# A change to a kernel

A Trainium2 kernel in Tile for eight cores. Each change is traced through the code before it is run; then its result is given, and at the end why.

## The inputs

From the reference program:

~~~python
D_MODEL = 1024
BATCH = 1
SEQ = 512
DEPTH = 1
HEAD_DIM = 64
A_HEADS = 8
A_KV = 2
A_GROUP = A_HEADS // A_KV
A_WINDOW = 128
B_HEADS = 8
B_KV = 2
B_GROUP = B_HEADS // B_KV
CMP_LEN = 32
CMP_STRIDE = 16
CMP_HIDDEN = 256
SLC_LEN = 64
SLC_TOPK = 16
B_WINDOW = 512
Q_BLOCK = 128
REL_BUCKETS = 32
REL_MAX_EXACT = 16
REL_MAX_DIST = 128
PEER_HEADS = 8
PEER_KEYS = 128
PEER_EXPERTS = PEER_KEYS * PEER_KEYS
PEER_QDIM = 256
PEER_HALF = PEER_QDIM // 2
PEER_TOPK = 16
PEER_CHUNK = 128
PLE_DIM = 256
EPS = 1e-6
A_QW = A_HEADS * HEAD_DIM
A_KVW = A_KV * HEAD_DIM
B_QW = B_HEADS * HEAD_DIM
B_KVW = B_KV * HEAD_DIM
IN_SPLIT_SIZES = (A_QW, A_KVW, A_KVW, B_QW, B_KVW, B_KVW, B_KVW, B_KVW, B_KVW, B_KVW, 3 * B_HEADS, 2 * D_MODEL)
IN_COLS = sum(IN_SPLIT_SIZES)
kernel_name = "hybrid_swa_nsa_peer_block"
_drawn_inputs = setup_float32
def setup_float32(seed: int = 0) -> dict:
    key = jax.random.key(0)
    ks = jax.random.split(key, 32)
    f32 = jnp.float32
    def nrm(k, shape, scale):
        return jax.random.normal(k, shape, f32) * scale
    L, D = DEPTH, D_MODEL
    return {
        'x': nrm(ks[0], (BATCH, SEQ, D), 1.0),
        'p': nrm(ks[1], (DEPTH, BATCH, SEQ, PLE_DIM), 1.0),
        'g_mix': 1.0 + nrm(ks[2], (L, D), 0.05),
        'w_in': nrm(ks[3], (L, D, IN_COLS), D ** -0.5),
        'a_sink': nrm(ks[4], (L, A_KV, A_GROUP), 0.5),
        'rel_bias': nrm(ks[5], (REL_BUCKETS, A_HEADS + B_HEADS), 0.5),
        'cmp_pos': nrm(ks[6], (L, CMP_LEN, HEAD_DIM), 0.1),
        'cmp_k_w1': nrm(ks[7], (L, CMP_LEN * HEAD_DIM, CMP_HIDDEN), (CMP_LEN * HEAD_DIM) ** -0.5),
        'cmp_k_w2': nrm(ks[8], (L, CMP_HIDDEN, HEAD_DIM), CMP_HIDDEN ** -0.5),
        'cmp_v_w1': nrm(ks[9], (L, CMP_LEN * HEAD_DIM, CMP_HIDDEN), (CMP_LEN * HEAD_DIM) ** -0.5),
        'cmp_v_w2': nrm(ks[10], (L, CMP_HIDDEN, HEAD_DIM), CMP_HIDDEN ** -0.5),
        'w_up_a': nrm(ks[11], (L, A_QW, D), A_QW ** -0.5),
        'w_up_b': nrm(ks[12], (L, B_QW, D), B_QW ** -0.5),
        'w_o': nrm(ks[13], (L, D, D), D ** -0.5),
        'g_ffn': 1.0 + nrm(ks[14], (L, D), 0.05),
        'peer_wq': nrm(ks[15], (L, D, PEER_HEADS * PEER_QDIM), D ** -0.5),
        'peer_k1': nrm(ks[16], (L, PEER_KEYS, PEER_HALF), PEER_HALF ** -0.5),
        'peer_k2': nrm(ks[17], (L, PEER_KEYS, PEER_HALF), PEER_HALF ** -0.5),
        'peer_u': nrm(ks[18], (L, PEER_EXPERTS, D), D ** -0.5),
        'peer_v': nrm(ks[19], (L, PEER_EXPERTS, D), 0.5),
        'g_ple': 1.0 + nrm(ks[20], (L, D), 0.05),
        'w_ple_gate': nrm(ks[21], (L, D, D), D ** -0.5),
        'w_ple': nrm(ks[22], (L, PLE_DIM, D), PLE_DIM ** -0.5),
        'g_final': 1.0 + nrm(ks[23], (D,), 0.05),
    }
def setup_float32(seed=0):
    import zlib
    import numpy as np
    out = dict(_drawn_inputs(seed))
    spreads = {}
    factors = {'a_sink': 6.374, 'g_ple': 6.548}
    for name, (base, spread) in spreads.items():
        noise = np.random.default_rng([zlib.crc32(name.encode()), seed]).standard_normal(out[name].shape)
        drawn = base * np.exp(spread * noise) if base else spread * noise
        out[name] = __import__('jax').numpy.asarray(drawn.astype(out[name].dtype))
    for name, factor in factors.items():
        out[name] = (out[name] * factor).astype(out[name].dtype)
    return out
def setup_inputs():
    return {k: jnp.asarray(v).astype(jnp.bfloat16) for k, v in setup_float32(0).items()}
~~~

## The kernel

This version passes the check below. Parts that the changes do not touch are left out, as marked.

~~~python
import numpy as np
import ml_dtypes
import concourse.bass as bass
import concourse.tile as tile
from concourse import mybir
from concourse.kernels.custom_comms.mesh import tile_mesh_einops_device
F32 = mybir.dt.float32
BF = mybir.dt.bfloat16
FH = mybir.dt.float16
I32 = mybir.dt.int32
ACT = mybir.ActivationFunctionType
ALU = mybir.AluOpType
AX = mybir.AxisListType
CORES = ("core_a", "core_b", "hbm")
GROUPS = [list(range(8))]
NEG = -1.0e30
# ... lines 17 to 29 left out
def _bias_select():
    sel = np.zeros((33, 2, 384), np.float32)
    for m in range(384):
        d = 255 - m
        if d >= 0:
            b = _bucket_of(d)
            sel[b, 0, m] = 1.0
            if d < 128:
                sel[b, 1, m] = 1.0
            else:
                sel[32, 1, m] = NEG
        else:
            sel[32, 0, m] = NEG
            sel[32, 1, m] = NEG
    return sel.astype(ml_dtypes.bfloat16)
def kernel(tc, ins, outs):
    nc = tc.nc
    out = outs[0]
    pid = nc.partition_id()
    grp = nc.snap(pid // 4, min_val=0, max_val=1)
    x = ins["x"][0]
# ... lines 51 to 61 stand in the diff
        def tp_tile(shape, name, dt=BF):
# ... lines 63 to 78 stand in the diff
        wcol(192, grp * 64 + 1536, 64)
# ... lines 80 to 108 stand in the diff
        def preload(func):
            nc.scalar.activation(junk[:], eps[:], func)
        preload(ACT.Sqrt)
        ident = con.tile([128, 128], BF, name="ident")
# ... lines 113 to 157 stand in the diff
        xo = con.tile([64, 1024], BF, name="xo", tag="c_d")
# ... lines 159 to 192 stand in the diff
            nc.scalar.activation(rstd[:, n:n + 1], ssq[:, n:n + 1], ACT.Sqrt, bias=eps[:], scale=1.0 / 1024)
# ... lines 194 to 204 stand in the diff
            for c in range(8):
                nc.tensor.matmul(pz[:], lhsT=wz[:, c, c0:c0 + m], rhs=hT[:, c, :], start=(c == 0), stop=(c == 7))
            return pz
        qT = con.tile([128, 512], FH, name="qT", tag="c_a")
        kT = con.tile([128, 512], FH, name="kT", tag="c_e")
        kwT = con.tile([128, 512], FH, name="kwT", tag="c_f")
        pz = proj(0, 128)
# ... lines 212 to 217 stand in the diff
                v = src.rearrange("d (b l2) -> d b l2", l2=2)[:, :, l2]
                for lh in range(2):
                    vv = v[:, lh * 8:lh * 8 + 31 * 8].rearrange("d (b l) -> d l b", l=8)
                    nc.vector.tensor_tensor(
                        out=cin[l2 * 64:(l2 + 1) * 64, j, lh * 8:(lh + 1) * 8, :], in0=vv,
                        in1=posT[:, lh * 8:(lh + 1) * 8, l2:l2 + 1].to_broadcast((64, 8, 31)), op=ALU.add)
        pz = proj(256, 128)
        nc.scalar.copy(kwT[64:128, :], pz[64:128, :])
# ... lines 226 to 228 left out
        vnat = con.tile([128, 4, 192], FH, name="vnat", tag="c_i")
        eg = con.tile([128, 4, 3], F32, name="eg")
        osn = con.tile([128, 8, 64], FH, name="osn")
        PTc = con.tile([31, 4, 128], FH, name="PTc")
        vc = con.tile([31, 64], FH, name="vc")
        kcT = con.tile([128, 31], FH, name="kcT")
# ... lines 235 to 239 left out
        def scores(i):
            nk, k0, na = geo(i)
            qs = slice(i * 128, (i + 1) * 128)
            mx = wk.tile([128, 3], F32, name=f"mx{i}", tag="mx")
            den = wk.tile([128, 3], F32, name=f"den{i}", tag="den")
            P = Pt[i] = wk.tile([128, 1288], FH, name=f"P{i}", tag="P")
            st_[i] = den
            jobs = (
                (0, 0, nk, bB[:, 512 - nk:512], qT[64:128, qs], kT[64:128, 0:nk], nk),
                (1, nk, nk, bB[:, 512 - nk:512], qT[64:128, qs], kwT[64:128, 0:nk], nk),
                (2, 2 * nk, na + 1, bA[:, 256 - na:257], qT[0:64, qs], kT[0:64, k0:nk], na),
            )
            for b, o, w, bias, q_, k_, kn in jobs:
                s_ = mm_tile([128, w], f"s{i}_{b}")
                nc.tensor.matmul(s_[:], lhsT=ident[:], rhs=bias, start=True, stop=False, skip_group_check=True)
                nc.tensor.matmul(s_[:, 0:kn], lhsT=q_, rhs=k_, start=False, stop=True, skip_group_check=True)
                nc.vector.tensor_reduce(mx[:, b:b + 1], s_[:], axis=AX.X, op=ALU.max, negate=True)
                nc.scalar.activation(P[:, o:o + w], s_[:], ACT.Exp, bias=mx[:, b:b + 1], accum_out=den[:, b:b + 1])
        def scale_p(i):
            nk, k0, na = geo(i)
            den, P = st_[i], Pt[i]
            nc.vector.tensor_mul(den[:, 0:2], den[:, 0:2], eg[:, i, 1:3])
            nc.vector.reciprocal(den[:], den[:])
            for b, o, w in ((0, 0, nk), (1, nk, nk), (2, 2 * nk, na)):
                nc.vector.tensor_scalar_mul(P[:, o:o + w], P[:, o:o + w], den[:, b:b + 1])
        def trans(i):
            nk, k0, na = geo(i)
            nb = (2 * nk + na) // 128
            P = Pt[i]
            PT = PTt[i] = wk.tile([128, 10, 128], FH, name=f"PT{i}", tag="PT")
            for b0 in range(0, nb, 8):
                n_ = min(8, nb - b0)
                pt = tp_tile([128, n_, 128], f"pt{i}_{b0}", FH)
                for b in range(n_):
                    nc.tensor.transpose(pt[:, b, :], P[:, (b0 + b) * 128:(b0 + b + 1) * 128], idh[:])
                h_ = max(n_ // 2, 1)
                nc.vector.tensor_copy(PT[:, b0:b0 + h_, :], pt[:, 0:h_, :])
                if n_ > h_:
                    nc.scalar.copy(PT[:, b0 + h_:b0 + n_, :], pt[:, h_:n_, :])
        def pv_(i):
            nk, k0, na = geo(i)
            PT, n = PTt[i], i + 1
            ops = sm_tile([128, 128], f"ops{i}")
            for kb in range(n):
                nc.tensor.matmul(ops[64:128, :], lhsT=vnat[:, kb, 64:128], rhs=PT[:, kb, :], start=(kb == 0), stop=False)
                nc.tensor.matmul(ops[64:128, :], lhsT=vnat[:, kb, 128:192], rhs=PT[:, n + kb, :], start=False, stop=False)
            nc.tensor.matmul(ops[64:128, :], lhsT=vc[:], rhs=PTc[:, i, :], start=False, stop=True)
            for kb in range(na // 128):
                nc.tensor.matmul(ops[0:64, :], lhsT=vnat[:, k0 // 128 + kb, 0:64], rhs=PT[:, 2 * n + kb, :],
                                 start=(kb == 0), stop=(kb == na // 128 - 1))
# ... lines 290 to 296 stand in the diff
            nc.scalar.copy(vnat[:, n, :], pv[:, 0:192])
            nc.scalar.activation(eg[:, n, :], pv[:, 192:216].rearrange("p (j h) -> p j h", h=8)[:, :, bass.ds(pid, 1)],
# ... lines 299 to 310 stand in the diff
        nc.vector.tensor_mul(h2_[:], hv[:], hv[:])
# ... lines 312 to 322 stand in the diff
        nc.scalar.mul(kcT[64:128, :], kcps[64:128, :], 0.5)
        vcps = sm_tile([31, 64], "vcps")
# ... lines 325 to 332 stand in the diff
                             stop=(i == 3), skip_group_check=True)
        mxc = con.tile([128, 4], F32, name="mxc")
        dnc = con.tile([128, 4], F32, name="dnc")
        pcf = con.tile([128, 4, 32], F32, name="pcf")
        pch = con.tile([128, 4, 32], FH, name="pch")
# ... lines 338 to 386 stand in the diff
        kkT = con.tile([128, 2, 128], BF, name="kkT")
        nc.vector.tensor_copy(kkT[:], kkps[:])
        pps = tp_tile([128, 2, 64], "pps")
        for j in range(2):
# ... lines 391 to 398 stand in the diff
            ya = mm_tile([128, 4, 64], f"ya{h}")
            yb = sm_tile([128, 4, 64], f"yb{h}")
# ... lines 401 to 407 stand in the diff
                    nc.tensor.matmul(yb[:, c, :], lhsT=wup[64:128, r, cc], rhs=orc[64:128, r, :], start=(r == 0), stop=(r == 7))
            mixa = wk.tile([128, 4, 64], F32, name="mixa", tag="k2", bufs=4)
            mixb = wk.tile([128, 4, 64], F32, name="mixb", tag="k2", bufs=4)
# ... lines 411 to 416 stand in the diff
            for k in range(8):
                nc.tensor.matmul(x2p[:, c, :], lhsT=wo[:, k, c * 128:(c + 1) * 128], rhs=mix[:, k, :],
                                 start=False, stop=(k == 7))
        def b3(ap2):
            return ap2.unsqueeze(1).to_broadcast((128, 8, 64))
        def gb(g, n=8):
            return g.unsqueeze(2).to_broadcast((128, n, 64))
        x2T = con.tile([128, 8, 64], F32, name="x2T")
        h2T = con.tile([128, 8, 64], FH, name="h2T")
        sq = wk.tile([128, 8, 64], BF, name="sq", tag="k2", bufs=4)
# ... lines 427 to 432 stand in the diff
        rs = wk.tile([128, 64], F32, name="rs")
        nc.scalar.activation(rs[:], st[:], ACT.Sqrt, bias=eps[:], scale=1.0 / 1024)
        nc.vector.reciprocal(rs[:], rs[:])
# ... lines 436 to 454 stand in the diff
                    g4 = 2 * q4 + g2
                    nc.tensor.matmul(sps[:, f, g2, :], lhsT=pq[:, f, 2 * g4:2 * g4 + 2, :].rearrange("p a t -> p (a t)"),
                                     rhs=kkT[:, f, :], start=True, stop=True)
            sp = wk.tile([128, 4, 128], F32, name=f"sp{q4}", tag="k2", bufs=4)
            nc.vector.scalar_tensor_tensor(out=sp[:].bitcast(I32), in0=sps[:].rearrange("p f g n -> p (f g) n").bitcast(I32), scalar=-128,
                                           in1=iota_i[:].unsqueeze(1).to_broadcast((128, 4, 128)),
                                           op0=ALU.bitwise_and, op1=ALU.bitwise_or)
            sp2 = wk.tile([128, 4, 128], F32, name=f"sp2{q4}", tag="k2", bufs=4)
            vs = [V[:, f, 2 * q4 + g2, :] for f in range(2) for g2 in range(2)]
            for n in range(4):
                nc.vector.max(out=vs[n][:, 0:8], in_=sp[:, n, :])
            for n in range(4):
# ... lines 467 to 481 stand in the diff
        cand = con.tile([128, 4, 54], F32, name="cand", tag="c_g")
        pay = con.tile([128, 4, 54], I32, name="pay", tag="c_h0")
        o = 0
        for a0, a1, nb in ((0, 1, 16), (1, 2, 8), (2, 4, 5), (4, 8, 3), (8, 16, 1)):
            na = a1 - a0
            shp = (128, 4, na, nb)
            for dst, src, op in ((cand, V, ALU.add), (pay, Ix, ALU.bitwise_or)):
                nc.vector.tensor_tensor(
                    out=dst[:, :, o:o + na * nb].rearrange("p g (a b) -> p g a b", b=nb),
                    in0=src[:, 0, :, a0:a1].unsqueeze(3).to_broadcast(shp),
                    in1=src[:, 1, :, 0:nb].unsqueeze(2).to_broadcast(shp), op=op)
            o += na * nb
        SC = con.tile([128, 4, 16], F32, name="SC")
        SP = con.tile([128, 4, 16], F32, name="SP")
        def top16(dst, src, nm):
            c2 = wk.tile([128, 4, 54], F32, name=f"c2{nm}", tag="c2", bufs=1)
            for g4 in range(4):
                nc.vector.max(out=dst[:, g4, 0:8], in_=src[:, g4, :])
            for g4 in range(4):
                nc.vector.match_replace(out=c2[:, g4, :], in_to_replace=dst[:, g4, 0:8], in_values=src[:, g4, :], imm_value=-3.0e38)
# ... lines 502 to 511 left out
        candi = cand[:].bitcast(I32)
        nc.vector.scalar_tensor_tensor(out=candi, in0=candi, scalar=-16384, in1=pay[:], op0=ALU.bitwise_and, op1=ALU.bitwise_or)
        top16(SP, cand, "b")
        SPi = SP[:].bitcast(I32)
        i1i = con.tile([128, 4, 16], I32, name="i1i")
        i2i = con.tile([128, 4, 16], I32, name="i2i")
# ... lines 518 to 522 left out
        Xm = con.tile([128, 3, 2, 64], FH, name="Xm", tag="c_h1")
        nc.gpsimd.memset(Xm[:], 0.0)
        for hp in range(2):
            pr = slice(hp * 64, hp * 64 + 64)
            v4 = lambda q: Xm[pr, q, hp, :].rearrange("p (g k) -> p g k", g=4)
# ... lines 528 to 533 stand in the diff
        T3 = con.tile([128, 3, 64], FH, name="T3", tag="c_i")
        nc.vector.tensor_copy(T3[:], tps[:])
        ohm = big.tile([128, 2, 2, 128, 16], FH, name="ohm", tag="t16d")
# ... lines 537 to 542 stand in the diff
            nc.vector.tensor_tensor(out=oh[:, 0], in0=iota_r[:], in1=tb(0), op=ALU.is_equal)
            nc.vector.tensor_tensor(out=oh[:, 0], in0=oh[:, 0], in1=tb(2), op=ALU.mult)
            nc.vector.tensor_tensor(out=oh[:, 1], in0=iota_r[:], in1=tb(1), op=ALU.is_equal)
            for t4 in range(4):
                gp = sm_tile([128, 4, 128], f"gp{q}_{t4}")
                for tt in range(4):
                    t = t4 * 4 + tt
# ... lines 550 to 574 stand in the diff
        snds = big.tile([128, 4, 8, 2, 64], FH, name="snds", tag="t16b")
        rcvs = big.tile([128, 4, 8, 2, 64], FH, name="rcvs", tag="t8a")
        sgp = tp_tile([128, 8, 64], "sgp", F32)
        st3 = tp_tile([128, 64], "st3", F32)
# ... lines 579 to 590 stand in the diff
                    nc.scalar.copy(snds[:, h, :, d, :], op_[:].rearrange("p (s t) -> p s t", s=8))
            tile_mesh_einops_device(tc, rcvs[:, h].rearrange("p r d t -> p r (d t)"), snds[:, h].rearrange("p s d t -> p s (d t)"),
                                    rearrange="R P S F -> S P R F", replica_groups=GROUPS)
        def sum_piece(h):
            sp_ = sm_tile([128, 2, 64], f"xs{h}")
            for r in range(8):
                nc.tensor.matmul(sp_[:], lhsT=idh[:], rhs=rcvs[:, h, r], start=(r == 0), stop=(r == 7))
            ks = slice(2 * h, 2 * h + 2)
            nc.vector.tensor_add(x3T[:, ks, :], sp_[:], x2T[:, ks, :])
            nc.vector.tensor_tensor(out=g3[:, ks, :], in0=x3T[:, ks, :], in1=gb(gple[:, ks], 2), op=ALU.mult)
            nc.scalar.activation(sq3[:, ks, :], x3T[:, ks, :], ACT.Square)
            for k in (2 * h, 2 * h + 1):
                nc.tensor.matmul(st3[:], lhsT=ones[:], rhs=sq3[:, k, :], start=(k == 0), stop=(k == 7), skip_group_check=True)
            for k in (2 * h, 2 * h + 1):
                for c in range(8):
# ... lines 606 to 611 stand in the diff
        sum_piece(3)
        rs3 = wk.tile([128, 64], F32, name="rs3", tag="rs")
# ... lines 614 to 616 left out
        sg = wk.tile([128, 8, 64], F32, name="sg", tag="k2", bufs=4)
        nc.vector.tensor_tensor(out=sg[:], in0=sgp[:], in1=b3(rs3[:]), op=ALU.mult)
        nc.scalar.activation(sg[:], sg[:], ACT.Tanh, scale=0.5)
        preload(ACT.Sqrt)
        x4T = wk.tile([128, 8, 64], F32, name="x4T", tag="k2", bufs=4)
        nc.vector.scalar_tensor_tensor(out=sg[:], in0=sg[:], scalar=1.0, in1=pwT[:], op0=ALU.add, op1=ALU.mult)
        nc.vector.tensor_add(x4T[:], sg[:], x3T[:])
        sq4 = wk.tile([128, 8, 64], BF, name="sq4", tag="k2", bufs=4)
        nc.scalar.activation(sq4[:], x4T[:], ACT.Square)
        yT = wk.tile([128, 8, 64], F32, name="yT", tag="k2", bufs=4)
        nc.vector.tensor_tensor(out=yT[:], in0=x4T[:], in1=gb(gfin), op=ALU.mult)
        st4 = sm_tile([64, 1], "st4")
        for c in range(8):
            nc.tensor.matmul(st4[:], lhsT=sq4[:, c, :], rhs=ones[:, 0:1], start=(c == 0), stop=(c == 7))
        rs4 = wk.tile([64, 1], F32, name="rs4")
# ... lines 632 to 645 stand in the diff
~~~

## The check

Each version is built for the chip and then run in the instruction-level simulator with its race detector on. The run must end, and the outputs must be finite and agree with the reference within bounds. A version can fail by a data race, a semaphore race, a deadlock, NaN or inf, wrong values, a read of memory that it has not written, or a refusal by the build. The simulator fills memory that was never written with NaN and refuses most reads of bytes that still belong to an earlier tile. Tile gives a tile its slot at its first write; tiles of one tag take their slots in the order in which the code first writes them, while other ready work may be reordered; a deadlock over slots is found when the kernel is built.

## Change 1, to the kernel above

~~~diff
--- before.py
+++ after.py
@@ -51,11 +51,14 @@
     w_in = ins["w_in"][0]
     def kp(ap, p=128):
         return ap.rearrange("(c p) n -> p c n", p=p)
+    E = mybir.EngineType
+    SYNC = mybir.DependencyInfo(mybir.DependencyClass.Sync, mybir.DependencyReason.DATA)
     with (
         tc.sbuf_pool(name="big", bufs=1) as big,
         tc.sbuf_pool(name="con", bufs=1) as con,
         tc.sbuf_pool(name="wk", bufs=2) as wk,
         tc.psum_pool(name="ps", bufs=1) as ps,
+        tc.manual_schedule(engines={E.PE, E.Activation, E.DVE, E.SP}),
     ):
         def mm_tile(shape, name):
             return ps.tile(shape, F32, name=name, tag="mm", bufs=3)
@@ -63,16 +66,33 @@
             return ps.tile(shape, dt, name=name, tag="tp", bufs=3)
         def sm_tile(shape, name):
             return ps.tile(shape, F32, name=name, tag="sm", bufs=2)
+        def after(ins, dep):
+            tc.add_manual_dep(ins.ins, dep.ins.name, SYNC, reason="keep the DMA queue short")
+        bulk = []
+        def ld(out_, in_, gate=None, depth=None):
+            ins = nc.sync.dma_start(out=out_, in_=in_)
+            if depth is not None and len(bulk) >= depth:
+                after(ins, bulk[-depth])
+            if gate is not None:
+                after(ins, gate)
+            bulk.append(ins)
+            return ins
+        rel = con.tile([32, 16], BF, name="rel")
+        nc.scalar.dma_start(out=rel[:], in_=ins["rel_bias"][:, :])
+        sel_d = nc.inline_tensor(_bias_select(), name="bias_select")
+        sel = con.tile([33, 2, 384], BF, name="sel", tag="c_g")
+        nc.scalar.dma_start(out=sel[:], in_=sel_d[:])
+        grow = con.tile([32, 128], BF, name="grow")
+        nc.scalar.dma_start(out=grow[0:8, :], in_=ins["g_mix"][0].rearrange("(c p) -> c p", p=128))
+        for j, nm in ((1, "g_ffn"), (2, "g_ple")):
+            nc.gpsimd.dma_start(out=grow[8 * j:8 * j + 8, :], in_=ins[nm][0].rearrange("(c p) -> c p", p=128))
+        nc.gpsimd.dma_start(out=grow[24:32, :], in_=ins["g_final"][:].rearrange("(c p) -> c p", p=128))
         x_sb = big.tile([128, 4, 1024], BF, name="x_sb", tag="t8a")
         for n in range(4):
-            nc.sync.dma_start(out=x_sb[:, n, :], in_=x[n * 128:(n + 1) * 128, :])
-        grow = con.tile([32, 128], BF, name="grow")
-        for j, nm in enumerate(("g_mix", "g_ffn", "g_ple")):
-            nc.gpsimd.dma_start(out=grow[8 * j:8 * j + 8, :], in_=ins[nm][0].rearrange("(c p) -> c p", p=128))
-        nc.gpsimd.dma_start(out=grow[24:32, :], in_=ins["g_final"][:].rearrange("(c p) -> c p", p=128))
+            ld(x_sb[:, n, :], x[n * 128:(n + 1) * 128, :])
         wz = big.tile([128, 8, 920], BF, name="wz", tag="t16d")
         def wcol(dst, src, n):
-            nc.sync.dma_start(out=wz[:, :, dst:dst + n], in_=kp(w_in[:, bass.ds(src, n)]))
+            ld(wz[:, :, dst:dst + n], kp(w_in[:, bass.ds(src, n)]))
         wcol(0, pid * 64, 64)
         wcol(64, pid * 64 + 768, 64)
         wcol(128, grp * 64 + 512, 64)
@@ -80,29 +100,55 @@
         wcol(256, grp * 64 + 1280, 64)
         wcol(320, grp * 64 + 1792, 64)
         wcol(384, grp * 64 + 1408, 64)
-        w1 = big.tile([128, 2, 16, 256], BF, name="w1", tag="t16a")
-        nc.sync.dma_start(out=w1[:, 0], in_=kp(ins["cmp_k_w1"][0]))
         wcol(448, grp * 64 + 640, 64)
         wcol(512, grp * 64 + 1664, 64)
         wcol(576, grp * 64 + 1920, 64)
-        nc.sync.dma_start(out=wz[:, :, 640:664], in_=kp(w_in[:, 2048:2072]))
-        nc.sync.dma_start(out=w1[:, 1], in_=kp(ins["cmp_v_w1"][0]))
+        ld(wz[:, :, 640:664], kp(w_in[:, 2048:2072]))
+        w1 = big.tile([128, 2, 16, 256], BF, name="w1", tag="t16a")
+        for j, nm in enumerate(("cmp_k_w1", "cmp_v_w1")):
+            for c in range(4):
+                ld(w1[:, j, 4 * c:4 * c + 4], kp(ins[nm][0][c * 512:(c + 1) * 512]), depth=4)
         w2 = con.tile([128, 2, 2, 64], BF, name="w2")
-        nc.sync.dma_start(out=w2[:, 0], in_=kp(ins["cmp_k_w2"][0]))
-        nc.sync.dma_start(out=w2[:, 1], in_=kp(ins["cmp_v_w2"][0]))
-        wcol(664, pid * 128 + 2072, 128)
-        wcol(792, pid * 128 + 3096, 128)
-        tabs = con.tile([33, 2], BF, name="tabs")
-        nc.vector.memset(tabs[32:33, :], 1.0)
-        nc.gpsimd.dma_start(out=tabs[0:32, 0:1], in_=ins["rel_bias"][:, bass.ds(pid, 1)])
-        nc.gpsimd.dma_start(out=tabs[0:32, 1:2], in_=ins["rel_bias"][:, bass.ds(pid + 8, 1)])
-        sel_d = nc.inline_tensor(_bias_select(), name="bias_select")
-        sel = con.tile([33, 2, 384], BF, name="sel", tag="c_g")
-        nc.gpsimd.dma_start(out=sel[:], in_=sel_d[:])
-        pos_sb = con.tile([32, 64], BF, name="pos_sb")
-        nc.gpsimd.dma_start(out=pos_sb[:], in_=ins["cmp_pos"][0])
-        sink1 = con.tile([128, 1], BF, name="sink1")
-        nc.gpsimd.dma_start(out=sink1[:], in_=ins["a_sink"][0].to_broadcast((128, 1)))
+        ld(w2[:, 0], kp(ins["cmp_k_w2"][0]))
+        ld(w2[:, 1], kp(ins["cmp_v_w2"][0]))
+        u_d = ins["peer_u"][0]
+        uT = big.tile([128, 16, 8, 128], BF, name="uT")
+        us = {}
+        def load_u(e, gate=None):
+            if e in (0, 1, 2, 3, 8, 9, 10, 11):
+                us[e] = wk.tile([128, 1024], BF, name=f"us{e}", tag="us", bufs=4)[:]
+            elif e == 4:
+                t = big.tile([128, 4, 1024], BF, name="us4", tag="t8a")
+                for k in range(4):
+                    us[4 + k] = t[:, k]
+            elif e == 12:
+                t = big.tile([128, 4, 1024], BF, name="us12", tag="t8b")
+                for k in range(4):
+                    us[12 + k] = t[:, k]
+            ld(us[e], u_d[e * 128:(e + 1) * 128, :], depth=3, gate=gate)
+        def tr_u(e, eng):
+            ups = tp_tile([128, 8, 128], f"ups{e}")
+            for c in range(8):
+                nc.tensor.transpose(ups[:, c, :], us[e][:, c * 128:(c + 1) * 128], ident[:])
+            if eng == "a":
+                nc.scalar.copy(uT[:, e], ups[:])
+            else:
+                nc.vector.tensor_copy(uT[:, e], ups[:])
+        for e in range(4):
+            load_u(e)
+        wup = big.tile([128, 8, 1024], BF, name="wup", tag="t16b")
+        for j, nm in enumerate(("w_up_a", "w_up_b")):
+            for c in range(4):
+                ld(wup[64 * j:64 * j + 64, 2 * c:2 * c + 2], kp(ins[nm][0][c * 128:(c + 1) * 128], 64), depth=3)
+        wo = big.tile([128, 8, 1024], BF, name="wo", tag="t16c")
+        for c in range(0, 8, 2):
+            ld(wo[:, c:c + 2], kp(ins["w_o"][0][c * 128:(c + 2) * 128]), depth=2)
+        for c in range(2):
+            for j in range(2):
+                ld(wz[:, 4 * c:4 * c + 4, 664 + 128 * j:792 + 128 * j],
+                   kp(w_in[c * 512:(c + 1) * 512, bass.ds(pid * 128 + 2072 + 1024 * j, 128)]), depth=3)
+        for e in range(4, 8):
+            load_u(e)
         eps = con.tile([128, 1], F32, name="eps")
         nc.vector.memset(eps[:], EPS)
         junk = con.tile([128, 1], F32, name="junk")
@@ -113,45 +159,45 @@
         nc.vector.memset(ident[:], 1.0)
         nc.gpsimd.affine_select(out=ident[:], in_=ident[:], pattern=[[-1, 128]], compare_op=ALU.is_equal,
                                 fill=0.0, base=0, channel_multiplier=1)
+        ones = con.tile([128, 128], BF, name="ones")
+        nc.vector.memset(ones[:], 1.0)
+        cmask = con.tile([128, 4, 32], BF, name="cmask")
+        nc.vector.memset(cmask[:], 0.0)
+        nc.gpsimd.affine_select(out=cmask[:], in_=cmask[:], pattern=[[128, 4], [-16, 32]], compare_op=ALU.is_ge,
+                                fill=NEG, base=-31, channel_multiplier=1)
+        nc.gpsimd.memset(cmask[:, :, 31:32], -1.0e29)
+        iota_i = con.tile([128, 128], I32, name="iota_i")
+        nc.gpsimd.iota(iota_i[:], pattern=[[1, 128]], base=0, channel_multiplier=0)
         idh = con.tile([128, 128], FH, name="idh")
         nc.vector.tensor_copy(idh[:], ident[:])
         idf = con.tile([128, 128], F32, name="idf")
         nc.vector.tensor_copy(idf[:], ident[:])
         id2 = con.tile([128, 64], FH, name="id2")
         nc.vector.tensor_add(id2[:], ident[:, 0:64], ident[:, 64:128])
-        ones = con.tile([128, 128], BF, name="ones")
-        nc.vector.memset(ones[:], 1.0)
-        iota_i = con.tile([128, 128], I32, name="iota_i")
-        nc.gpsimd.iota(iota_i[:], pattern=[[1, 128]], base=0, channel_multiplier=0)
-        cmask = con.tile([128, 4, 32], BF, name="cmask")
-        nc.vector.memset(cmask[:], 0.0)
-        nc.gpsimd.affine_select(out=cmask[:], in_=cmask[:], pattern=[[128, 4], [-16, 32]], compare_op=ALU.is_ge,
-                                fill=NEG, base=-31, channel_multiplier=1)
-        nc.gpsimd.memset(cmask[:, :, 31:32], -1.0e29)
-        gps = tp_tile([128, 32], "gps")
-        nc.tensor.transpose(gps[:], grow[:], ident[0:32, 0:32])
-        gT = con.tile([128, 32], F32, name="gT")
-        nc.vector.tensor_copy(gT[:], gps[:])
-        gmix, gffn, gple, gfin = (gT[:, 8 * j:8 * j + 8] for j in range(4))
+        pos_sb = con.tile([32, 64], BF, name="pos_sb")
+        nc.gpsimd.dma_start(out=pos_sb[:], in_=ins["cmp_pos"][0])
+        sink1 = con.tile([128, 1], BF, name="sink1")
+        nc.gpsimd.dma_start(out=sink1[:], in_=ins["a_sink"][0].to_broadcast((128, 1)))
         tabb = con.tile([33, 2, 128], BF, name="tabb")
-        for j in range(2):
-            nc.vector.tensor_copy(tabb[:, j, :], tabs[:, j:j + 1].to_broadcast((33, 128)))
+        nc.vector.memset(tabb[32:33], 1.0)
+        nc.vector.tensor_copy(tabb[0:32, 0, :], rel[:, bass.ds(pid, 1)].to_broadcast((32, 128)))
+        nc.vector.tensor_copy(tabb[0:32, 1, :], rel[:, bass.ds(pid + 8, 1)].to_broadcast((32, 128)))
         bA = con.tile([128, 257], BF, name="bA")
         bB = con.tile([128, 512], BF, name="bB")
-        for j in range(2):
+        erow = []
+        for j in (1, 0):
             eps_ps = sm_tile([128, 384], f"eps_ps{j}")
             nc.tensor.matmul(eps_ps[:], lhsT=tabb[:, j, :], rhs=sel[:, 1 - j, :], start=True, stop=True)
-            erow = con.tile([128, 384], BF, name=f"erow{j}", tag=f"c_h{j}")
-            nc.vector.tensor_copy(erow[:], eps_ps[:])
+            er = con.tile([128, 384], BF, name=f"erow{j}", tag=f"c_h{j}")
+            nc.vector.tensor_copy(er[:], eps_ps[:])
             scr = nc.dram_tensor(f"bias_scr{j}", [128, 384], BF, kind="Internal")
-            nc.gpsimd.dma_start(out=scr[:], in_=erow[:])
+            nc.gpsimd.dma_start(out=scr[:], in_=er[:])
             skew = bass.AP(tensor=scr, offset=127, ap=[[383, 128], [1, 256]])
             if j == 0:
                 nc.gpsimd.dma_start(out=bA[:, 0:256], in_=skew)
-                nc.vector.tensor_copy(bA[:, 256:257], sink1[:])
             else:
                 nc.gpsimd.dma_start(out=bB[:, 256:512], in_=skew)
-                nc.vector.tensor_copy(bB[:, 0:256], erow[:, 0:1].to_broadcast((128, 256)))
+                nc.vector.tensor_copy(bB[:, 0:256], er[:, 0:1].to_broadcast((128, 256)))
         kk = con.tile([128, 2, 128], BF, name="kk")
         nc.gpsimd.dma_start(out=kk[:, 0], in_=ins["peer_k1"][0])
         nc.gpsimd.dma_start(out=kk[:, 1], in_=ins["peer_k2"][0])
@@ -159,34 +205,17 @@
         nc.gpsimd.dma_start(out=xo[:], in_=x[bass.ds(pid * 64, 64), :])
         p_sb = con.tile([64, 256], BF, name="p_sb")
         nc.gpsimd.dma_start(out=p_sb[:], in_=ins["p"][0, 0])
-        posps = tp_tile([64, 32], "posps")
-        nc.tensor.transpose(posps[:], pos_sb[:], ident[0:32, 0:32])
-        posT = con.tile([64, 16, 2], F32, name="posT")
-        nc.vector.tensor_copy(posT[:], posps[:].rearrange("p (a b) -> p a b", b=2))
-        u_d = ins["peer_u"][0]
-        uT = big.tile([128, 16, 8, 128], BF, name="uT")
-        us = {}
-        def load_u(e):
-            us[e] = wk.tile([128, 1024], BF, name=f"us{e}", tag="us", bufs=4)
-            nc.sync.dma_start(out=us[e][:], in_=u_d[e * 128:(e + 1) * 128, :])
-        def tr_u(e, eng):
-            ups = tp_tile([128, 8, 128], f"ups{e}")
-            for c in range(8):
-                nc.tensor.transpose(ups[:, c, :], us[e][:, c * 128:(c + 1) * 128], ident[:])
-            if eng == "a":
-                nc.scalar.copy(uT[:, e], ups[:])
-            else:
-                nc.vector.tensor_copy(uT[:, e], ups[:])
-            if e + 4 < 16:
-                load_u(e + 4)
-        for e in range(4):
-            load_u(e)
-        wup = big.tile([128, 8, 1024], BF, name="wup", tag="t16b")
-        nc.sync.dma_start(out=wup[0:64], in_=kp(ins["w_up_a"][0], 64))
-        nc.sync.dma_start(out=wup[64:128], in_=kp(ins["w_up_b"][0], 64))
+        gps = tp_tile([128, 8], "gps")
+        nc.tensor.transpose(gps[:], grow[0:8, :], ident[0:8, 0:8])
+        gmix = con.tile([128, 8], F32, name="gmix")
+        nc.vector.tensor_copy(gmix[:], gps[:])
         hT = big.tile([128, 8, 512], FH, name="hT", tag="t8b")
         ssq = con.tile([128, 4], F32, name="ssq")
         rstd = con.tile([128, 4], F32, name="rstd")
+        xps = {}
+        def x_evac(n):
+            nc.vector.tensor_tensor(out=hT[:, :, n * 128:(n + 1) * 128], in0=xps[n][:],
+                                    in1=gmix[:].unsqueeze(2).to_broadcast((128, 8, 128)), op=ALU.mult)
         for n in range(4):
             xsq = wk.tile([128, 1024], BF, name="xsq", tag="k2", bufs=4)
             nc.scalar.activation(xsq[:], x_sb[:, n, :], ACT.Square, accum_out=ssq[:, n:n + 1])
@@ -194,11 +223,12 @@
             nc.vector.reciprocal(rstd[:, n:n + 1], rstd[:, n:n + 1])
             xn = wk.tile([128, 1024], FH, name="xn", tag="k2", bufs=4)
             nc.vector.tensor_scalar_mul(xn[:], x_sb[:, n, :], rstd[:, n:n + 1])
-            xps = tp_tile([128, 8, 128], f"xps{n}", FH)
+            xps[n] = tp_tile([128, 8, 128], f"xps{n}", FH)
             for c in range(8):
-                nc.tensor.transpose(xps[:, c, :], xn[:, c * 128:(c + 1) * 128], idh[:])
-            nc.vector.tensor_tensor(out=hT[:, :, n * 128:(n + 1) * 128], in0=xps[:],
-                                    in1=gmix.unsqueeze(2).to_broadcast((128, 8, 128)), op=ALU.mult)
+                nc.tensor.transpose(xps[n][:, c, :], xn[:, c * 128:(c + 1) * 128], idh[:])
+            if n:
+                x_evac(n - 1)
+        x_evac(3)
         preload(ACT.Exp)
         def proj(c0, m):
             pz = mm_tile([m, 512], f"pz{c0}")
@@ -212,6 +242,11 @@
         nc.scalar.mul(qT[:], pz[:], 0.125)
         pz = proj(128, 128)
         nc.scalar.copy(kT[:], pz[:])
+        posps = tp_tile([64, 32], "posps")
+        nc.tensor.transpose(posps[:], pos_sb[:], ident[0:32, 0:32])
+        posT = con.tile([64, 16, 2], F32, name="posT")
+        nc.vector.tensor_copy(posT[:], posps[:].rearrange("p (a b) -> p a b", b=2))
+        nc.vector.tensor_copy(bA[:, 256:257], sink1[:])
         cin = con.tile([128, 2, 16, 31], FH, name="cin", tag="c_b")
         def fill_cmp(j, src):
             for l2 in range(2):
@@ -290,7 +325,7 @@
             nc.vector.tensor_copy(osn[:, 2 * i:2 * i + 2, :], ops[:].rearrange("p (s t) -> p s t", s=2))
         scores(3)
         for n in range(4):
-            pv = mm_tile([128, 216], f"pv{n}")
+            pv = sm_tile([128, 216], f"pv{n}")
             for c in range(8):
                 nc.tensor.matmul(pv[:], lhsT=hT[:, c, n * 128:(n + 1) * 128], rhs=wz[:, c, 448:664],
                                  start=(c == 0), stop=(c == 7))
@@ -299,12 +334,14 @@
                                  ACT.Exp, scale=-1.0)
         nc.vector.tensor_scalar_add(eg[:], eg[:], 1.0)
         scale_p(3)
-        hps = mm_tile([128, 2, 2, 32], "hps")
+        scores(2)
+        hps = sm_tile([128, 2, 2, 32], "hps")
         for j in range(2):
             for hh in range(2):
                 for lp in range(16):
                     nc.tensor.matmul(hps[:, j, hh, 0:31], lhsT=w1[:, j, lp, hh * 128:(hh + 1) * 128], rhs=cin[:, j, lp, :],
                                      start=(lp == 0), stop=(lp == 15))
+        trans(3)
         hv = con.tile([128, 4, 31], F32, name="hv")
         nc.vector.tensor_copy(hv[:], hps[:].rearrange("p a b c -> p (a b) c")[:, :, 0:31])
         h2_ = con.tile([128, 4, 31], F32, name="h2_")
@@ -312,11 +349,11 @@
         nc.vector.tensor_scalar(h2_[:], h2_[:], 0.044715, 1.0, op0=ALU.mult, op1=ALU.add)
         nc.vector.tensor_mul(h2_[:], h2_[:], hv[:])
         nc.scalar.activation(h2_[:], h2_[:], ACT.Tanh, scale=0.7978845608028654)
+        scale_p(2)
         hid = con.tile([128, 4, 31], FH, name="hid")
         nc.vector.scalar_tensor_tensor(out=hid[:], in0=h2_[:], scalar=1.0, in1=hv[:], op0=ALU.add, op1=ALU.mult)
-        scores(2)
-        trans(3)
-        scale_p(2)
+        tr_u(0, "a")
+        scores(1)
         kcps = sm_tile([128, 31], "kcps")
         for hh in range(2):
             nc.tensor.matmul(kcps[64:128, :], lhsT=w2[:, 0, hh, :], rhs=hid[:, hh, :], start=(hh == 0), stop=(hh == 1))
@@ -325,8 +362,9 @@
         for hh in range(2):
             nc.tensor.matmul(vcps[:], lhsT=hid[:, 2 + hh, :], rhs=w2[:, 1, hh, :], start=(hh == 0), stop=(hh == 1))
         nc.scalar.mul(vc[:], vcps[:], 0.5)
-        scores(1)
-        sc_ = mm_tile([128, 4, 32], "sc_")
+        trans(2)
+        scale_p(1)
+        sc_ = sm_tile([128, 4, 32], "sc_")
         nc.tensor.matmul(sc_[:], lhsT=ident[:], rhs=cmask[:], start=True, stop=False, skip_group_check=True)
         for i in range(4):
             nc.tensor.matmul(sc_[:, i, 0:31], lhsT=qT[64:128, i * 128:(i + 1) * 128], rhs=kcT[64:128, :], start=False,
@@ -338,49 +376,51 @@
         nc.vector.tensor_reduce(mxc[:], sc_[:], axis=AX.X, op=ALU.max)
         nc.vector.tensor_tensor(out=pcf[:], in0=sc_[:], in1=mxc[:].unsqueeze(2).to_broadcast((128, 4, 32)), op=ALU.subtract)
         nc.scalar.activation(pcf[:], pcf[:], ACT.Exp)
+        tr_u(1, "v")
+        scores(0)
         nc.vector.tensor_reduce(dnc[:], pcf[:], axis=AX.X, op=ALU.add)
         nc.vector.tensor_mul(dnc[:], dnc[:], eg[:, :, 0])
         nc.vector.reciprocal(dnc[:], dnc[:])
         nc.vector.tensor_tensor(out=pch[:], in0=pcf[:], in1=dnc[:].unsqueeze(2).to_broadcast((128, 4, 32)), op=ALU.mult)
-        tr_u(0, "v")
-        trans(2)
-        scale_p(1)
         pct = tp_tile([31, 4, 128], "pct", FH)
         for i in range(4):
             nc.tensor.transpose(pct[:, i, :], pch[:, i, 0:31], idh[:])
         nc.scalar.copy(PTc[:], pct[:])
-        scores(0)
+        tr_u(2, "v")
         pv_(3)
-        tr_u(1, "v")
+        trans(1)
+        scale_p(0)
+        pv_(2)
+        trans(0)
+        pv_(1)
+        pv_(0)
+        orc = con.tile([128, 8, 64], FH, name="orc")
+        tile_mesh_einops_device(tc, orc[:], osn[:], rearrange="R P S F -> S P R F", replica_groups=GROUPS)
         mgs = con.tile([128, 8, 2, 64], FH, name="mgs", tag="c_c")
         for j in range(2):
             pm = proj(664 + 128 * j, 128)
             em = wk.tile([128, 512], FH, name="em", tag="k2", bufs=4)
             nc.scalar.activation(em[:], pm[:], ACT.Tanh, scale=0.5)
             nc.vector.tensor_scalar(mgs[:, :, j, :], em[:].rearrange("p (s t) -> p s t", s=8), 0.5, 0.5, op0=ALU.mult, op1=ALU.add)
-            if j == 0:
-                trans(1)
-                scale_p(0)
-                pv_(2)
         mgr = con.tile([128, 8, 2, 64], FH, name="mgr")
         f3 = "p s a t -> p s (a t)"
         tile_mesh_einops_device(tc, mgr[:].rearrange(f3), mgs[:].rearrange(f3), rearrange="R P S F -> S P R F",
-                                replica_groups=GROUPS)
-        trans(0)
-        pv_(1)
-        tr_u(2, "v")
-        pv_(0)
+                                replica_groups=GROUPS, stream="m")
         preload(ACT.Sqrt)
-        orc = con.tile([128, 8, 64], FH, name="orc")
-        tile_mesh_einops_device(tc, orc[:], osn[:], rearrange="R P S F -> S P R F", replica_groups=GROUPS)
-        wo = big.tile([128, 8, 1024], BF, name="wo", tag="t16c")
-        nc.sync.dma_start(out=wo[:], in_=kp(ins["w_o"][0]))
-        wqh = []
-        for j in range(2):
-            wqh.append(big.tile([128, 8, 1024], BF, name=f"wq{j}", tag=f"t16{'ef'[j]}"))
-            nc.sync.dma_start(out=wqh[j][:], in_=kp(ins["peer_wq"][0])[:, :, j * 1024:(j + 1) * 1024])
-        for e in range(3, 8):
+        wqh = [big.tile([128, 8, 1024], BF, name=f"wq{j}", tag=f"t16{'ef'[j]}") for j in range(2)]
+        def load_wq(j, gate=None):
+            for c in range(0, 8, 2):
+                ld(wqh[j][:, c:c + 2], kp(ins["peer_wq"][0])[:, c:c + 2, j * 1024:(j + 1) * 1024], depth=2, gate=gate)
+        load_wq(0)
+        for e in range(8, 11):
+            load_u(e)
+        for e in range(3, 7):
             tr_u(e, "v" if e % 2 else "a")
+        gps3 = tp_tile([128, 32], "gps3")
+        nc.tensor.transpose(gps3[:], grow[:], ident[0:32, 0:32])
+        gT = con.tile([128, 32], F32, name="gT")
+        nc.vector.tensor_copy(gT[:], gps3[:])
+        gffn, gple, gfin = (gT[:, 8 * j:8 * j + 8] for j in (1, 2, 3))
         kkps = tp_tile([128, 2, 128], "kkps")
         for j in range(2):
             nc.tensor.transpose(kkps[:, j, :], kk[:, j, :], ident[:])
@@ -391,8 +431,6 @@
             nc.tensor.transpose(pps[:, j, :], p_sb[:, j * 128:(j + 1) * 128], ident[0:64, 0:64])
         pT = con.tile([128, 2, 64], BF, name="pT")
         nc.vector.tensor_copy(pT[:], pps[:])
-        iota_r = big.tile([128, 128, 16], FH, name="iota_r", tag="t8b")
-        nc.gpsimd.tensor_copy(iota_r[:], iota_i[:].unsqueeze(2).to_broadcast((128, 128, 16)))
         mix = con.tile([128, 8, 64], FH, name="mix")
         for h in range(2):
             cs = slice(4 * h, 4 * h + 4)
@@ -401,7 +439,9 @@
             for c in range(4):
                 cc = slice((4 * h + c) * 128, (4 * h + c + 1) * 128)
                 for r in range(8):
-                    nc.tensor.matmul(ya[:, c, :], lhsT=wup[0:64, r, cc], rhs=orc[0:64, r, :], start=(r == 0), stop=(r == 7))
+                    y0 = nc.tensor.matmul(ya[:, c, :], lhsT=wup[0:64, r, cc], rhs=orc[0:64, r, :], start=(r == 0), stop=(r == 7))
+                    if h + c + r == 0:
+                        first_y = y0
             for c in range(4):
                 cc = slice((4 * h + c) * 128, (4 * h + c + 1) * 128)
                 for r in range(8):
@@ -411,6 +451,11 @@
             nc.vector.tensor_mul(mixa[:], ya[:], mgr[:, cs, 0, :])
             nc.vector.tensor_mul(mixb[:], yb[:], mgr[:, cs, 1, :])
             nc.vector.tensor_add(mix[:, cs, :], mixa[:], mixb[:])
+        load_wq(1, gate=first_y)
+        load_u(11)
+        for e in range(12, 16):
+            load_u(e)
+        tr_u(7, "a")
         x2p = mm_tile([128, 8, 64], "x2p")
         for c in range(8):
             nc.tensor.matmul(x2p[:, c, :], lhsT=xo[:, c * 128:(c + 1) * 128], rhs=ident[0:64, 0:64], start=True, stop=False)
@@ -427,6 +472,7 @@
         nc.scalar.activation(sq[:], x2p[:], ACT.Square)
         xg = wk.tile([128, 8, 64], F32, name="xg", tag="k2", bufs=4)
         nc.vector.tensor_tensor(out=xg[:], in0=x2p[:], in1=gb(gffn), op=ALU.mult)
+        tr_u(8, "v")
         st = sm_tile([128, 64], "st_ffn")
         for c in range(8):
             nc.tensor.matmul(st[:], lhsT=ones[:], rhs=sq[:, c, :], start=(c == 0), stop=(c == 7))
@@ -436,19 +482,22 @@
         nc.vector.tensor_tensor(out=h2T[:], in0=xg[:], in1=b3(rs[:]), op=ALU.mult)
         nc.scalar.copy(x2T[:], x2p[:])
         preload(ACT.Gelu_apprx_tanh)
+        tr_u(9, "a")
+        tr_u(10, "v")
+        tr_u(11, "v")
         hall = big.tile([128, 8, 8, 64], FH, name="hall", tag="t8a")
         tile_mesh_einops_device(tc, hall[:].rearrange("p r c t -> p r (c t)"), h2T[:].rearrange("p c t -> p (c t)"),
                                 repeat="R P F -> S P R F", replica_groups=GROUPS)
         pq = con.tile([128, 2, 8, 64], FH, name="pq", tag="c_a")
         V = con.tile([128, 2, 4, 16], F32, name="V")
-        for q4 in range(2):
+        def q_half(q4):
             qp = sm_tile([128, 8, 64], f"qp{q4}")
             for jj in range(8):
                 for c in range(8):
                     nc.tensor.matmul(qp[:, jj, :], lhsT=wqh[q4][:, c, jj * 128:(jj + 1) * 128], rhs=h2T[:, c, :],
                                      start=(c == 0), stop=(c == 7))
             nc.scalar.copy(pq[:, :, q4 * 4:(q4 + 1) * 4, :], qp[:].rearrange("p (h f) t -> p f h t", f=2))
-        for q4 in range(2):
+        def s_half(q4):
             sps = tp_tile([128, 2, 2, 128], f"rs{q4}", F32)
             for f in range(2):
                 for g2 in range(2):
@@ -467,15 +516,29 @@
                 nc.vector.match_replace(out=sp2[:, n, :], in_to_replace=vs[n][:, 0:8], in_values=sp[:, n, :], imm_value=-3.0e38)
             for n in range(4):
                 nc.vector.max(out=vs[n][:, 8:16], in_=sp2[:, n, :])
+        q_half(0)
+        tr_u(12, "v")
+        tr_u(13, "a")
+        s_half(0)
+        q_half(1)
+        tr_u(14, "a")
+        s_half(1)
+        tr_u(15, "a")
+        iota_r = big.tile([128, 128, 16], FH, name="iota_r", tag="t8b")
+        nc.gpsimd.tensor_copy(iota_r[:], iota_i[:].unsqueeze(2).to_broadcast((128, 128, 16)))
         act = big.tile([128, 16, 512], FH, name="act", tag="t16e")
         def act_e(e):
             ap_ = mm_tile([128, 8, 64], f"ap{e}")
             for c in range(8):
-                nc.tensor.matmul(ap_[:], lhsT=uT[:, e, c, :], rhs=hall[:, :, c, :], start=(c == 0), stop=(c == 7))
+                a0 = nc.tensor.matmul(ap_[:], lhsT=uT[:, e, c, :], rhs=hall[:, :, c, :], start=(c == 0), stop=(c == 7))
             nc.scalar.activation(act[:, e, :], ap_[:].rearrange("p r t -> p (r t)"), ACT.Gelu_apprx_tanh)
-        for e in range(8):
+            return a0
+        first_a = act_e(0)
+        v_h = [big.tile([128, 8, 1024], BF, name=f"v{j}", tag=t) for j, t in ((0, "t16a"), (1, "t16c"))]
+        for e in range(0, 16, 2):
+            ld(v_h[e // 8][:, e % 8:e % 8 + 2, :], kp(ins["peer_v"][0])[:, e:e + 2, :], depth=2, gate=first_a)
+        for e in range(1, 6):
             act_e(e)
-            tr_u(8 + e, "a")
         Ix = con.tile([128, 2, 4, 16], I32, name="Ix")
         nc.vector.tensor_scalar(Ix[:, 0], V[:, 0].bitcast(I32), 127, 7, op0=ALU.bitwise_and, op1=ALU.logical_shift_left)
         nc.vector.tensor_scalar(Ix[:, 1], V[:, 1].bitcast(I32), 127, None, op0=ALU.bitwise_and)
@@ -528,6 +591,7 @@
             nc.vector.tensor_copy(v4(0), i1i[pr])
             nc.vector.tensor_copy(v4(1), i2i[pr])
             nc.vector.tensor_tensor(out=v4(2), in0=ge[pr], in1=gs[pr].unsqueeze(2).to_broadcast((64, 4, 16)), op=ALU.mult)
+        act_e(6)
         tps = sm_tile([128, 3, 64], "tps")
         for q in range(3):
             nc.tensor.matmul(tps[:, q, :], lhsT=Xm[:, q].rearrange("p a b -> p (a b)"), rhs=id2[:], start=True, stop=True)
@@ -537,6 +601,8 @@
         Gs = big.tile([128, 4, 8, 16, 16], FH, name="Gs", tag="t16b")
         Gr = big.tile([128, 4, 8, 16, 16], FH, name="Gr", tag="t16f")
         f4 = "p s i t -> p s (i t)"
+        act_e(7)
+        act_e(8)
         for q in range(4):
             oh = ohm[:, q % 2]
             tb = lambda k: T3[:, k, 16 * q:16 * q + 16].unsqueeze(1).to_broadcast((128, 128, 16))
@@ -550,25 +616,19 @@
                     nc.tensor.matmul(gp[:, tt, :], lhsT=oh[:, 1, :, t], rhs=oh[:, 0, :, t], start=True, stop=True)
                 nc.scalar.copy(Gs[:, q, :, :, t4 * 4:t4 * 4 + 4].rearrange("p s i t -> p (s i) t"), gp[:].rearrange("p t i -> p i t"))
             tile_mesh_einops_device(tc, Gr[:, q].rearrange(f4), Gs[:, q].rearrange(f4), rearrange="R P S F -> S P R F", replica_groups=GROUPS)
-            act_e(8 + 2 * q)
-            act_e(9 + 2 * q)
-        v_h = [big.tile([128, 8, 1024], BF, name=f"v{j}", tag=t) for j, t in ((0, "t16a"), (1, "t16c"))]
-        for e in range(4):
-            nc.sync.dma_start(out=v_h[e // 2][:, 4 * (e % 2):4 * (e % 2) + 4, :], in_=kp(ins["peer_v"][0])[:, 4 * e:4 * e + 4, :])
+            for e in ((9, 10), (11, 12), (13,), (14, 15))[q]:
+                act_e(e)
         wple = big.tile([128, 2, 1024], BF, name="wple", tag="t8b")
-        nc.sync.dma_start(out=wple[:], in_=kp(ins["w_ple"][0]))
+        ld(wple[:], kp(ins["w_ple"][0]), depth=2)
         wg = big.tile([128, 8, 1024], BF, name="wg", tag="t16d")
-        nc.sync.dma_start(out=wg[:], in_=kp(ins["w_ple_gate"][0]))
-        pwp = sm_tile([128, 8, 64], "pwp")
-        for c in range(8):
-            for k in range(2):
-                nc.tensor.matmul(pwp[:, c, :], lhsT=wple[:, k, c * 128:(c + 1) * 128], rhs=pT[:, k, :], start=(k == 0), stop=(k == 1))
-        pwT = con.tile([128, 8, 64], F32, name="pwT", tag="c_c")
-        nc.scalar.mul(pwT[:], pwp[:], 0.5)
+        def w_mult(e, q0, q1):
+            a4 = act[:, e, :].rearrange("p (r q t) -> p r q t", r=8, q=4)[:, :, q0:q1, :]
+            nc.vector.tensor_mul(a4, a4, Gr[:, q0:q1, :, e, :].rearrange("p q r t -> p r q t"))
+        for e in range(16):
+            w_mult(e, 0, 2)
+        for e in range(16):
+            w_mult(e, 2, 4)
         preload(ACT.Sqrt)
-        for e in range(16):
-            a4 = act[:, e, :].rearrange("p (r q t) -> p r q t", r=8, q=4)
-            nc.vector.tensor_mul(a4, a4, Gr[:, :, :, e, :].rearrange("p q r t -> p r q t"))
         x3T = con.tile([128, 8, 64], F32, name="x3T", tag="c_b")
         g3 = con.tile([128, 8, 64], BF, name="g3", tag="c_e")
         sq3 = con.tile([128, 8, 64], BF, name="sq3", tag="c_f")
@@ -579,12 +639,14 @@
         zero = con.tile([128, 512], BF, name="zero", tag="c_a")
         nc.gpsimd.memset(zero[:], 0.0)
         nc.tensor.matmul(sgp[:].rearrange("p c t -> p (c t)"), lhsT=ident[:], rhs=zero[:], start=True, stop=False, skip_group_check=True)
+        last_o = []
         def out_piece(h):
             for d in range(2):
                 dc = 2 * h + d
                 op_ = mm_tile([128, 512], f"op{dc}")
                 for e in range(16):
-                    nc.tensor.matmul(op_[:], lhsT=v_h[e // 8][:, e % 8, dc * 128:(dc + 1) * 128], rhs=act[:, e, :], start=(e == 0), stop=(e == 15))
+                    o0 = nc.tensor.matmul(op_[:], lhsT=v_h[e // 8][:, e % 8, dc * 128:(dc + 1) * 128], rhs=act[:, e, :], start=(e == 0), stop=(e == 15))
+                last_o.append(o0)
                 if d == 0:
                     nc.vector.tensor_copy(snds[:, h, :, d, :], op_[:].rearrange("p (s t) -> p s t", s=8))
                 else:
@@ -606,6 +668,14 @@
                     nc.tensor.matmul(sgp[:, c, :], lhsT=wg[:, k, c * 128:(c + 1) * 128], rhs=g3[:, k, :],
                                      start=False, stop=(k == 7), skip_group_check=True)
         out_piece(0)
+        for c in range(0, 8, 2):
+            ld(wg[:, c:c + 2], kp(ins["w_ple_gate"][0][c * 128:(c + 2) * 128]), depth=2, gate=last_o[0])
+        pwp = sm_tile([128, 8, 64], "pwp")
+        for c in range(8):
+            for k in range(2):
+                nc.tensor.matmul(pwp[:, c, :], lhsT=wple[:, k, c * 128:(c + 1) * 128], rhs=pT[:, k, :], start=(k == 0), stop=(k == 1))
+        pwT = con.tile([128, 8, 64], F32, name="pwT", tag="c_c")
+        nc.scalar.mul(pwT[:], pwp[:], 0.5)
         for h in range(1, 4):
             out_piece(h)
             sum_piece(h - 1)
@@ -632,14 +702,15 @@
         nc.scalar.activation(rs4[:], st4[:], ACT.Sqrt, bias=eps[0:64], scale=1.0 / 1024)
         nc.vector.reciprocal(rs4[:], rs4[:])
         yo = con.tile([64, 1024], BF, name="yo", tag="c_d")
-        yall = big.tile([64, 8, 1024], BF, name="yall", tag="t16b")
+        yall = big.tile([64, 2, 8, 512], BF, name="yall", tag="t16b")
         for h in range(2):
             yps = mm_tile([64, 4, 128], f"yps{h}")
             for c in range(4):
                 nc.tensor.transpose(yps[:, c, :], yT[:, 4 * h + c, :], idf[:])
+            yh = yo[:, h * 512:(h + 1) * 512]
             if h == 0:
-                nc.vector.tensor_scalar_mul(yo[:, 0:512], yps[:].rearrange("p c d -> p (c d)"), rs4[:])
+                nc.vector.tensor_scalar_mul(yh, yps[:].rearrange("p c d -> p (c d)"), rs4[:])
             else:
-                nc.scalar.mul(yo[:, 512:1024], yps[:].rearrange("p c d -> p (c d)"), rs4[:])
-        tile_mesh_einops_device(tc, yall[:], yo[:], repeat="R P F -> S P R F", replica_groups=GROUPS)
-        nc.sync.dma_start(out=out[0].rearrange("(r t) d -> t r d", r=8), in_=yall[:])
+                nc.scalar.mul(yh, yps[:].rearrange("p c d -> p (c d)"), rs4[:])
+            tile_mesh_einops_device(tc, yall[:, h], yh, repeat="R P F -> S P R F", replica_groups=GROUPS, stream=f"y{h}")
+            nc.sync.dma_start(out=out[0].rearrange("(r t) d -> t r d", r=8)[:, :, h * 512:(h + 1) * 512], in_=yall[:, h])
~~~

### Trace

1. The hunks in order.
- Context: adds `tc.manual_schedule` for PE, Activation, DVE and SP, plus helpers `after`, `ld` and list `bulk`.
- Early loads: `rel`, `sel` and `grow[0:8]` go to the ACT queue; `tabs` is replaced by `rel`. `w1`, `wup`, `wo` and `wz` columns 664 to 919 are loaded in pieces on SP.
- `us4` (t8a) and `us12` (t8b) join the four `us` slots.
- Setup: `ident`-derived tiles reordered; `tabb` filled from `rel`; bias loop runs j=1 then j=0; `gmix` gets its own tile; `x_evac` lags by one.
- `posT` and the sink column of `bA` move after `kT`.
- Attention: `pv`, `hps`, `sc_` move from tag mm to sm; scores, trans, scale_p and pv_ are interleaved anew.
- Gates move after attention; the orc collective comes before the mgr collective, which has `stream="m"`.
- PEER: `q_half`, `s_half`, `tr_u`, `act_e` re-interleaved; `iota_r` and `v_h` move; `w_mult` splits the multiply.
- Tail: `wg` loads gated, `pwp` moved, `yall` becomes [64,2,8,512] with two collectives.

2. Is there an in-order deadlock? With fixed program order on four engines, an instruction hangs only if its slot or gate depends on something written later in the code. Each tag can be walked on that basis.

3. Tag P, two slots: writes are scores(3), scores(2), scores(1), scores(0). P1 needs P3 released; `trans(3)` stands after the hps matmuls and before `scores(1)`. P0 needs P2; `trans(2)` stands before `scale_p(1)`, hence before `scores(0)`. Tag den: den1 needs `scale_p(3)`, den0 needs `scale_p(2)`; both are earlier. Tag PT: `trans(1)` takes PT3's slot after `pv_(3)`, and `trans(0)` takes PT2's after `pv_(2)`. No reversed dependency appears.

4. PSUM is 3 mm + 3 tp + 2 sm = 8 banks, unchanged. The sm sequence is eps_ps1, eps_ps0, pv0 to pv3, hps, kcps, vcps, sc_, ops3, ops2 and on. kcps follows pv3's ACT readers; vcps needs hps read by `nc.vector.tensor_copy(hv[:], hps...` ; sc_ needs kcps read by `nc.scalar.mul(kcT...`; ops3 needs vcps read by the `vc` multiply; ops2 needs the two DVE reads of `sc_`. All precede. hps holds four groups in one bank, but each finishes before the next `start`, so cleared written-bits spoil no open sum. The `sc_` accumulation still begins with one full-width start matmul.

5. Does the lagged `x_evac` starve tag tp? Order is gps, xps0, xps1, xps2, xps3. xps2 takes gps's slot, already copied to `gmix`. xps3 takes xps0's, released by `x_evac(0)` in trip n=1. Trip 3 runs `x_evac(2)` and the closing `x_evac(3)` covers the last. All four hT quarters are written before `proj`.

6. SP order against slots. us4 on t8a waits for the readers of x_sb, which need only the four x loads and early setup. `load_u(8)`, `(9)`, `(10)` take the slots of us0, us1, us2; `tr_u(0)`, `tr_u(1)`, `tr_u(2)` are all earlier, during attention. `load_u(11)` stands after `tr_u(3)`. us12 on t8b waits for hT, whose last readers are the gate projections, earlier again. `load_wq(1, gate=first_y)` waits on a matmul that needs orc and wup, neither queued behind it: wup was loaded far earlier.

7. Are all expert blocks transposed after loading? tr_u runs 0,1,2, then 3 to 6, then 7, 8, 9, 10, 11, 12, 13, 14, 15: sixteen, each after its `ld`. `hall` (t8a) follows `tr_u(7)`; `iota_r` (t8b) follows `tr_u(15)`. act_e runs 0, 1 to 5, 6, 7, 8, then (9,10), (11,12), (13), (14,15): every block once, all before `w_mult`.

8. Later SP loads. v0 on t16a follows w1's last read in hps; v1 on t16c follows wo's read in x2p; gate `first_a` precedes. wple on t8b waits for iota_r, last read in trip q=3, whose instructions stand earlier and need no later SP load. wg on t16d follows ohm; its gate `last_o[0]` is appended inside `out_piece(0)`, before the loads. sum_piece(0) first reads wg after `out_piece(1)`. pwp reads wple after its load; pwT is written well before `sg` uses it.

9. Shapes of the pieces. w1: 512 rows give [128,4,256] for `4*c:4*c+4`, the same row mapping as before. wup: 128 rows with p=64 give [64,2,1024]. wo: 256 rows give [128,2,1024]. wz: columns 664 and 792 receive 2072 and 3096 plus pid*128, as before. peer_v: e=6 fills v0 blocks 6:8, e=8 fills v1 blocks 0:2. These agree.

10. Bias table. Row 32 of `tabb` is set by `memset(tabb[32:33], 1.0)`, rows 0 to 31 by the two copies. Columns pid and pid+8 peak at 15 of 16. Could DVE read a bf16 column at an odd column? The Trainium skill's SBUF page asks only for element alignment, 2 bytes here. The matmul then reads 33 written rows. The j order affects only issue; scr names differ.

11. New names and moved reads. `gps` reads only grow[0:8], filled by the ACT DMA; `gps3` reads all 32 rows, filled by four DMAs, and gffn, gple, gfin come from gT columns 8, 16, 24. posT is written before the fill_cmp definition and so before its calls. bA column 256 is written before scores. `us[e]` is an access pattern and takes the slice in tr_u. rel adds 32 bytes a partition and gmix 32 bytes, against 32 removed with tabs (4, padded to 32) and no other size change in big: us4 and us12 are 8 KiB each, equal to x_sb and hT.

12. Does splitting the multiply change a value? `w_mult` covers q 0:2 and 2:4 of `p (r q t)` with matching Gr axes, so each element is multiplied once before out_piece. wup, mgr and mix arithmetic are untouched.

13. Remaining places. `yall[:, h]` is [64,8,512], and the output slice `[:, :, h*512:(h+1)*512]` has the same shape. Halves of yo and yall are disjoint. The four k2 slots hold short-lived tiles read soon after. Queued DMAs are not ordered by issue, as the DMA page warns, but consumers here use tracked dependencies, and `after` adds waits marked Sync. The inside of `tile_mesh_einops_device` and its `stream` argument is not printed; neither supports a fault on the visible lines.

14. Weighing. No step left a reversed slot dependency, an unwritten read or a wrong slice. The riskiest new access is the reuse of t8a and t8b for us4 and us12 under a fixed order; `tr_u(7, "a")` before `hall` and `tr_u(15, "a")` before `iota_r` close it. The residual risk lies in the unprinted collective with distinct streams. The expected result is a pass.

Verdict before the run: it passes the check (chance of passing: 82 in 100).

### Result

The version passed the check.

## Why change 1 passed

A near version deadlocked:

~~~text
concourse.bass_interp.DeadlockException: Deadlock detected!
Tile PT1_668 (needed by I-676, InstTensorCopy from kernel.py::311) is waiting for a slot of tag 'PT' of pool 'wk' (bufs=2); all of that tag's slots are held by PT2_606, PT3_539.
If the tiles on a line above must be live at the same time, raise bufs= for their tag or give some of them another tag.
Core 0, ins I-677, InstTensorCopy from kernel.py::313 deadlocked waiting for instruction I-676, InstTensorCopy from kernel.py::311 to complete in instruction I-677
Core 0, ins I-678, InstTensorTensor from kernel.py::296 deadlocked waiting for instruction I-676, InstTensorCopy from kernel.py::311 to start in instruction I-678
[cut]
~~~

From that version to this one:

~~~diff
--- before.py
+++ after.py
@@ -383,6 +383,4 @@
         nc.vector.reciprocal(dnc[:], dnc[:])
         nc.vector.tensor_tensor(out=pch[:], in0=pcf[:], in1=dnc[:].unsqueeze(2).to_broadcast((128, 4, 32)), op=ALU.mult)
-        trans(1)
-        scale_p(0)
         pct = tp_tile([31, 4, 128], "pct", FH)
         for i in range(4):
@@ -390,7 +388,9 @@
         nc.scalar.copy(PTc[:], pct[:])
         tr_u(2, "v")
+        pv_(3)
+        trans(1)
+        scale_p(0)
+        pv_(2)
         trans(0)
-        pv_(3)
-        pv_(2)
         pv_(1)
         pv_(0)
~~~

The tightest place is tag `PT` of pool `wk` (`bufs=2`). Four tiles pass through it: PT3, PT2, PT1, PT0. PT1's first write can only have PT3's slot, which is freed when `pv_(3)` has read PT3. Here `pv_(3)` stands before `trans(1)`, and `pv_(2)` before `trans(0)`, so each release is written ahead of the write that needs it.

The near version had `trans(1)`, `scale_p(0)` and `trans(0)` ahead of `pv_(3)`. Its message names that state: PT1, needed by I-676 (InstTensorCopy), waits for a slot of 'PT' while PT2 and PT3 hold both. I-677 waits for I-676 to complete, and I-678 waits for it to start.

The cycle closes in at least two ways. On DVE, I-678 (the `tensor_mul` that opens `scale_p(0)`) is queued behind I-676; `trans(0)`, written ahead of `pv_(3)`, transposes the `P` that `scale_p(0)` scales, so PE does not reach `pv_(3)`. ACT closes it too. `nc.scalar.copy(PTc[:], pct[:])` was written after `trans(1)`, so behind the stalled I-677 (the `nc.scalar.copy` half of `trans(1)`, two lines below I-676's). `pv_(3)` reads `PTc[:, i, :]`, so it could not finish and free PT3.

The rule comes from the message and code: under `tc.manual_schedule`, which lists PE, Activation, DVE and SP, a slot's release must not depend, by data, by a slot or by an engine's written order, on the write waiting for it. On DVE the message shows the written order kept, since I-678 does not touch PT1 and still waits for I-676 to start; for PE and ACT it is inferred from the code. The pass does not settle chip behaviour.

The trace in hindsight. Step 3 decided it: "`trans(1)` takes PT3's slot after `pv_(3)`, and `trans(0)` takes PT2's after `pv_(2)`". Both orders stand in the code, and the near version reversed them. Step 2's rule, a slot depending on something written later, is the near version's fault.

The recounts agree: 3+3+2 = 8 PSUM banks, sixteen `tr_u`, sixteen `act_e`, 32+32 bytes added against 32.

Step 14 ranked t8a and t8b as riskiest; the near run points to `PT` as the closer risk. Step 3 did not follow what `pv_(3)` itself waits for: `PTc` from ACT, and the PE instructions written ahead of it. The simulator raised no fault over the left-out `geo` lines, or the `stream` arguments and unprinted collective of step 13.

To carry over. When a change fixes the order of several engines and reshuffles stages that share a two-slot tag, list the tag's tiles in first-write order. Check that the last reader of the tile two places back, with what that reader itself needs from every engine, is written before each new tile's first write.
